# A change to a kernel

A Trainium2 kernel in Tile for eight cores. Each change is traced through the code before it is run; then its result is given, and at the end why.

## The inputs

From the reference program:

~~~python
D_MODEL = 1024
BATCH = 1
SEQ = 2048
DEPTH = 1
DEC_BATCH = 1
DEC_SEQ = 512
PAST_LEN = 128
N_META = 16
EPS = 1e-6
CONV_WIDTH = 3 * D_MODEL // 8
CONV_HEADS = 6
POOL_GROUPS = 4
POOL_WINDOWS = (2, 4, 8, 16)
POOL_WIDTH = 3 * D_MODEL // 8
POOL_GROUP_DIM = POOL_WIDTH // POOL_GROUPS
FOURIER_HEADS = 4
FOURIER_WIDTH = D_MODEL - CONV_WIDTH - POOL_WIDTH
FOURIER_HEAD_DIM = FOURIER_WIDTH // FOURIER_HEADS
MIX_WIDTH = CONV_WIDTH + POOL_WIDTH + FOURIER_WIDTH
IN_WIDTH = 3 * CONV_WIDTH + POOL_WIDTH + FOURIER_WIDTH
D_FF = -(-8 * D_MODEL // (3 * 256)) * 256
kernel_name = "hymba_conv_pool_fourier_encoder"
_drawn_inputs = setup_float32
def setup_float32(seed: int = 0) -> dict:
    key = jax.random.key(0)
    ks = jax.random.split(key, 16)
    f32 = jnp.float32
    nrm = lambda k, shape, s: jax.random.normal(k, shape, f32) * s
    return {
        "x_prompt": nrm(ks[0], (BATCH, SEQ, D_MODEL), 1.0),
        "x_sample": nrm(ks[1], (DEC_BATCH, DEC_SEQ, D_MODEL), 1.0),
        "meta_tokens": nrm(ks[2], (N_META, D_MODEL), 1.0),
        "norm1_g": 1.0 + nrm(ks[3], (DEPTH, D_MODEL), 0.02),
        "w_in": nrm(ks[4], (DEPTH, D_MODEL, IN_WIDTH), D_MODEL ** -0.5),
        "conv_w": nrm(ks[5], (DEPTH, 3, CONV_WIDTH), 3 ** -0.5),
        "pool_w": nrm(ks[6], (DEPTH, POOL_GROUPS, POOL_GROUP_DIM, POOL_GROUP_DIM), POOL_GROUP_DIM ** -0.5),
        "pool_scale": 1.0 + nrm(ks[7], (DEPTH, POOL_WIDTH), 0.1),
        "mix_g": 1.0 + nrm(ks[8], (DEPTH, MIX_WIDTH), 0.02),
        "w_out": nrm(ks[9], (DEPTH, MIX_WIDTH, D_MODEL), MIX_WIDTH ** -0.5),
        "norm2_g": 1.0 + nrm(ks[10], (DEPTH, D_MODEL), 0.02),
        "w_gate_up": nrm(ks[11], (DEPTH, D_MODEL, 2 * D_FF), D_MODEL ** -0.5),
        "w_down": nrm(ks[12], (DEPTH, D_FF, D_MODEL), D_FF ** -0.5),
        "final_g": 1.0 + nrm(ks[13], (D_MODEL,), 0.02),
    }
def setup_float32(seed=0):
    import zlib
    import numpy as np
    out = dict(_drawn_inputs(seed))
    spreads = {}
    factors = {'norm1_g': 2.941, 'mix_g': 3.879, 'norm2_g': 5.215, 'final_g': 2.739}
    for name, (base, spread) in spreads.items():
        noise = np.random.default_rng([zlib.crc32(name.encode()), seed]).standard_normal(out[name].shape)
        drawn = base * np.exp(spread * noise) if base else spread * noise
        out[name] = __import__('jax').numpy.asarray(drawn.astype(out[name].dtype))
    for name, factor in factors.items():
        out[name] = (out[name] * factor).astype(out[name].dtype)
    return out
def setup_inputs():
    return {k: jnp.asarray(v).astype(jnp.bfloat16) for k, v in setup_float32(0).items()}
~~~

## The kernel

This version passes the check below. Parts that the changes do not touch are left out, as marked.

~~~python
from contextlib import ExitStack
import ml_dtypes
import numpy as np
import concourse.bass as bass
from concourse import mybir
from concourse.libnrt import (
    TRN2_NUM_CORES_PER_NODE,
    PhysicalAddress,
    get_dma_mask_from_physical,
    logical_to_physical_core_id,
)
BF = mybir.dt.bfloat16
F32 = mybir.dt.float32
ACTF = mybir.ActivationFunctionType
ALU = mybir.AluOpType
D = 1024
LP, LS = 2064, 528
NP_, NS = 128, 32
# ... lines 19 to 24 stand in the diff
NDFF = 2816
# ... lines 26 to 73 stand in the diff
        return np.cos(ang) / np.sqrt(length), np.sin(ang) / np.sqrt(length)
    for r in range(8):
        k = NP_ * r + 1 + np.arange(KP)
        ks = NS * r + 1 + np.arange(KS)
        for s in range(8):
            c, q = cs(NP_ * s + 1 + np.arange(128), k, LP)
# ... lines 80 to 92 stand in the diff
def _head_tables():
    a = np.arange(64)
    ang = 2 * np.pi * ((a[:, None] * a[None, :]) % 64) / 64
    out = np.zeros((128, 3, 128))
    for h in range(2):
        s = slice(64 * h, 64 * h + 64)
        out[s, 0, s] = np.cos(ang) / 8
# ... lines 100 to 106 stand in the diff
    out = np.zeros((8, 128, 4, NB), np.float64)
    for r in range(8):
# ... lines 109 to 119 stand in the diff
            dst[j] = (0, NP_ * r + 16 + j)
            dst[NG + j] = (1, LP - 1 - NP_ * r - j)
        for j in range(NS):
            dst[NP_ + j] = (2, NS * r + 16 + j)
            dst[NG + NP_ + j] = (3, LS - 1 - NS * r - j)
        for g, win in enumerate((2, 4, 8, 16)):
            left, right = win // 2, win - 1 - win // 2
            full = np.zeros((K_IN + 384, NT))
            for o, (seg, n) in dst.items():
                last = (LP if seg < 2 else LS) - 1
                lo, hi = max(n - left, 0), min(n + right, last)
                for m in range(lo, hi + 1):
                    full[where[(seg, m)], o] = 1.0 / (hi - lo + 1)
                full[where[(seg, n)], o] -= 1.0
            assert not full[:K_IN].any()
            full = full[K_IN:]
            c = 0
            used = np.zeros_like(full)
            for q, o0, w in BANDS:
                out[r, :, g, c:c + w] = full[128 * q:128 * q + 128, o0:o0 + w]
                used[128 * q:128 * q + 128, o0:o0 + w] = 1
                c += w
            assert not (full * (1 - used)).any()
    return out
# ... lines 144 to 150 stand in the diff
    return np.concatenate(parts, axis=2).astype(ml_dtypes.bfloat16)
TS0 = 8 * 2 * KP
T00 = TS0 + 8 * 2 * KS
HD0 = T00 + 2 * KN
BD0 = HD0 + 384
TABW = BD0 + 4 * NB
NODE = TRN2_NUM_CORES_PER_NODE
POOL_PIECES = ((0, 0, 0, 96, 0), (1, 1, 0, 32, 96), (2, 1, 32, 64, 0), (3, 2, 0, 64, 64), (4, 2, 64, 32, 0), (5, 3, 0, 96, 32))
def kernel(tc, ins, outs):
    nc = tc.nc
    sync, gp, dve, act, pe = nc.sync, nc.gpsimd, nc.vector, nc.scalar, nc.tensor
    groups = [list(range(8))]
    x, xs = ins["x_prompt"][0], ins["x_sample"][0]
    meta = ins["meta_tokens"]
    w_in, w_out = ins["w_in"][0], ins["w_out"][0]
    w_gu, w_dn = ins["w_gate_up"][0], ins["w_down"][0]
    c_perm = nc.inline_tensor(_static_perm(), name="c_perm")
    c_edge = nc.inline_tensor(_edge_perm(), name="c_edge")
    c_tab = nc.inline_tensor(_mixer_tables(), name="c_tab")
    with ExitStack() as top:
        per = top.enter_context(tc.sbuf_pool(name="per", bufs=1))
        gup = top.enter_context(tc.sbuf_pool(name="gup", bufs=5))
        psp = top.enter_context(tc.psum_pool(name="psp", bufs=8))
        def ps_tile():
            return psp.tile([128, 512], F32, name="ps")
        early = ExitStack()
# ... lines 177 to 200 stand in the diff
        def rows(src, v, lo, hi, n):
# ... lines 202 to 231 stand in the diff
        tab = ea.tile([128, TABW], BF, name="tab")
# ... lines 233 to 252 stand in the diff
        g1 = per.tile([128, 8], F32, name="g1")
        dve.tensor_copy(g1[:], g1ps[:, 0:8])
        def spread():
# ... lines 256 to 274 stand in the diff
            return pairview(t, A_O, S_O, NP_, NS, 0)
        tps = []
# ... lines 277 to 283 stand in the diff
                    pe.matmul(tp[:, c0:c0 + w], T[i][0:n, 128 * k:128 * k + 128], p, start=(q == 0), stop=(q == len(moves) - 1))
        head = [ps_tile() for _ in range(4)]
        for part in ((0,), (1,)):
            for k in range(4):
                transpose(head[k], k, part)
        for k in range(8):
# ... lines 290 to 299 stand in the diff
            if k == 3:
                hl = e1.tile([128, 4, 2], BF, name="hl")
                hlb = e1.tile([128, 4, 2, 128], BF, name="hlb")
                gp.tensor_copy(hl[:, :, 0], ms[:])
                gp.tensor_tensor(hl[:, :, 1], ms[:], hl[:, :, 0], op=ALU.subtract)
                gp.tensor_copy(hlb[:], hl[:].unsqueeze(3).to_broadcast([128, 4, 2, 128]))
        for k in (4, 5, 6, 7):
            xf_main(k)
        rps = ps_tile()
# ... lines 309 to 322 stand in the diff
        act.copy(gcol[:], gps[:, 0:36])
        gmix, g2, gfin, pscale, cw = gcol[:, 0:8], gcol[:, 8:16], gcol[:, 16:24], gcol[:, 24:27], gcol[:, 27:36]
        def cin(t):
            return pairview(t, A_O, S_O, NP_ + 2, NS + 2, 1)
        def cpk(t):
            v = t[:, 0:328].rearrange("p (g c) -> p g c", g=2)
            return v[:, :, 0:130], v[:, :, 130:164]
        Ro = ea.tile([128, NT], F32, name="Ro")
        for o, i in zip(outview(Ro), inview(R)):
            gp.tensor_copy(o, i)
        Rc2 = ea.tile([128, 328], F32, name="Rc2")
        for o, i in zip(cpk(Rc2), cin(R)):
            dve.tensor_tensor(o, i, i, op=ALU.mult)
        s1.close()
        e2 = early.enter_context(tc.sbuf_pool(name="e2", bufs=2, reuse_waits="tile"))
        mixin = ea.tile([128, 8, NT], F32, name="mixin")
        def conv_mm(ps, w, t):
            (om, os_) = cpk(ps)
            for k in range(8):
                im, is_ = cin(xg[:, k])
                wk_ = w[:, k, 128 * t:128 * t + 128]
                pe.matmul(om, wk_, im, start=(k == 0), stop=False)
                pe.matmul(os_, wk_, is_, start=False, stop=(k == 7))
        ys = []
        for k in range(8):
            for o, i in zip(outview(xo[:, k]), inview(xT[:, k])):
                gp.tensor_copy(o, i)
        pxas = {}
        def conv_xa(t):
            pxas[t] = ps_tile()
            conv_mm(pxas[t], w_xa, t)
        def conv_tile(t):
            conv_xa(t)
            conv_rest(t)
        def conv_rest(t):
            pxa = pxas[t]
            v = e2.tile([128, 332], F32, name="v")
            dve.tensor_tensor(v[:, 0:328], pxa[:, 0:328], Rc2[:], op=ALU.mult)
            pgc = ps_tile()
            conv_mm(pgc, w_gc, t)
            dve.tensor_tensor(v[:, 0:328], pgc[:, 0:328], v[:, 0:328], op=ALU.mult)
            y = e2.tile([128, 2, 162], F32, name="y")
            act.activation(y[:], v[:, 0:328].rearrange("p (g c) -> p g c", g=2)[:, :, 1:163], ACTF.Copy, scale=cw[:, 3 + t:4 + t])
            pl = v[:].rearrange("p (g c) -> p g c", g=2)[:, :, 0:162]
            pr = v[:, 2:326].rearrange("p (g c) -> p g c", g=2)
            dve.scalar_tensor_tensor(y[:], pl, cw[:, t:t + 1], y[:], op0=ALU.mult, op1=ALU.add)
            dve.scalar_tensor_tensor(y[:], pr, cw[:, 6 + t:7 + t], y[:], op0=ALU.mult, op1=ALU.add)
            yr = ea.tile([128, NT], F32, name=f"yr{t}")
            om, os_ = outview(yr)
            rm, rs = outview(Ro)
            gp.tensor_tensor(om, y[:, :, 0:NP_], rm, op=ALU.mult)
            gp.tensor_tensor(os_, y[:, :, 130:162], rs, op=ALU.mult)
            ys.append(yr)
        conv_xa(0)
        rtps = ps_tile()
        TOK = ((0, 128), (B_O, 128), (F_IN, 96), (K_IN, 128), (K_IN + 128, 128), (K_IN + 256, 128))
        for q, (c0, w) in enumerate(TOK):
            for h in range(2):
                pe.matmul(rtps[0:w, q:q + 1], Rp[:, h, c0:c0 + w], ones[0:1, 0:1], start=(q + h == 0), stop=(q + h == 6))
        rt = ea.tile([128, 7], F32, name="rt")
        dve.tensor_copy(rt[:, 0:2], rtps[:, 0:2])
        dve.tensor_copy(rt[0:96, 2:3], rtps[0:96, 2:3])
        dve.tensor_copy(rt[:, 3:6], rtps[:, 3:6])
        dve.tensor_scalar(rt[:, 6:7], rt[:, 1:2], -1.0, None, op0=ALU.mult)
        pay = ea.tile([128, 768], BF, name="pay")
        dve.memset(pay[96:128, 512:768], 0.0)
        xa_s = ea.tile([128, 256], F32, name="xa_s")
        act.activation(xa_s[:], xab[:, 0:256], ACTF.Copy, scale=rt[:, 0:1])
        dve.scalar_tensor_tensor(pay[:, 0:256], xab[:, 256:512], rt[:, 1:2], xa_s[:], op0=ALU.mult, op1=ALU.add)
        act.activation(pay[0:96, 512:768], xd[0:96, 0:256], ACTF.Copy, scale=rt[0:96, 2:3])
        dve.scalar_tensor_tensor(pay[:, 256:512], xab[:, 256:512], rt[:, 6:7], xa_s[:], op0=ALU.mult, op1=ALU.add)
        rec = ea.tile([128, 8, 768], BF, name="rec")
        with tc.collective(replica_groups=groups, shared_outs=[rec[:]], sems=1) as cc:
# ... lines 396 to 402 stand in the diff
        for h in range(2):
            sync.dma_start(out=wout[:, :, 512 * h:512 * h + 512], in_=wo_src[:, :, 512 * h:512 * h + 512])
        gu_src = w_gu.rearrange("(k p) c -> p k c", p=128)
        gut = []
        def load_gu(i):
            t = gup.tile([128, 8, 512], BF, name="gu")
            if i < 5:
                dve.tensor_copy(t[0:1, 0, 0:512:256], pay[0:1, 0:2])
            sync.dma_start(out=t[:, :, 0:256], in_=gu_src[:, :, 256 * i:256 * i + 256])
            sync.dma_start(out=t[:, :, 256:512], in_=gu_src[:, :, NDFF + 256 * i:NDFF + 256 * i + 256])
            gut.append(t)
        for i in range(5):
            load_gu(i)
        conv_rest(0)
        xp = ea.tile([128, 3, 384], BF, name="xp")
# ... lines 418 to 424 stand in the diff
        dd = ea.tile([96, 4, NT], BF, name="dd")
        for g in range(4):
            ps = ps_tile()
            c = BD0 + g * NB
            for q, (k0, o0, w) in enumerate(BANDS):
                pe.matmul(ps[0:96, o0:o0 + w], xp[:, k0, 96 * g:96 * g + 96], tab[:, c:c + w],
                          start=(q == 0), stop=(q == len(BANDS) - 1))
                c += w
            (act.copy if g % 2 else dve.tensor_copy)(dd[:, g], ps[0:96, 0:NT])
        mixb = ea.tile([128, 8, NT], BF, name="mixb")
        def square(t):
            sqm = e2.tile([128, NT], F32, name="sqm", bufs=3)
            act.activation(sqm[:], mixin[:, t], ACTF.Square)
            return sqm
        def total(eng, sq):
            for s in sq[1:-1]:
                eng.tensor_tensor(sq[0][:], sq[0][:], s[:], op=ALU.add)
            out = e2.tile([128, NT], BF, name="sqt")
            eng.tensor_tensor(out[:], sq[0][:], sq[-1][:], op=ALU.add)
            return out
        def branch_norm(lo, hi, sqt, width):
            ps = ps_tile()
            pe.matmul(ps[:, 0:NT], ones[:, 0:128], sqt[:], start=True, stop=True)
            rr = ea.tile([128, NT], F32, name=f"rr{lo}")
            rstd(rr[:], ps[:, 0:NT], 1.0 / width)
            for t in range(lo, hi):
                dve.scalar_tensor_tensor(mixb[:, t], mixin[:, t], gmix[:, t:t + 1], rr[:], op0=ALU.mult, op1=ALU.mult)
        psq = []
        for j in range(3):
            ps = ps_tile()
            for h in range(2):
                q = 2 * j + h
                pe.matmul(ps[:, 0:NT], pw[:, q, :], dd[:, POOL_PIECES[q][1], :], start=(h == 0), stop=(h == 1))
            act.activation(mixin[:, 3 + j], ps[:, 0:NT], ACTF.Copy, scale=pscale[:, j:j + 1])
            psq.append(square(3 + j))
        def gate_b(t):
            ps = ps_tile()
            om, os_ = outview(ps)
            for k in range(8):
                im, is_ = inview(xg[:, k])
                w = w_gb[:, k, 128 * t:128 * t + 128]
                pe.matmul(om, w, im, start=(k == 0), stop=False)
                pe.matmul(os_, w, is_, start=False, stop=(k == 7))
            dve.tensor_tensor(mixin[:, t], ps[:, 0:NT], ys[t][:], op=ALU.mult)
        gate_b(0)
# ... lines 470 to 476 stand in the diff
            f0 = 128 * ft
            pe.matmul(ps[:, 0:2 * KN], rec[0:96, 0, 512 + f0:512 + f0 + 128], tab[0:96, T00:HD0], start=True, stop=False)
            for s in range(8):
                pe.matmul(ps[:, 0:KP], rec[:, s, f0:f0 + 128], tmv[:, s, 0:KP], start=False, stop=False)
# ... lines 481 to 487 stand in the diff
        gate_b(1)
        fsq = []
        for ft in range(2):
            ps = ps_tile()
            for q, c0 in ((0, 0), (1, KN)):
                for o0, w, cin0, tab_i in ((0, NP_, 15, (0, 2)), (NP_, NS, KP + 15, (0, 2)),
                                           (NG, NP_, 0, (0, 1)), (NG + NP_, NS, KP, (0, 1))):
                    pe.matmul(ps[:, o0:o0 + w], hv[:, tab_i[q], :], csd[:, ft, c0 + cin0:c0 + cin0 + w],
                              start=(q == 0 and o0 == 0), stop=(q == 1 and o0 == NG + NP_))
            act.copy(mixin[:, 6 + ft], ps[:, 0:NT])
            fsq.append(square(6 + ft))
        gate_b(2)
        fsq = total(dve, fsq)
        asq = total(dve, [square(t) for t in range(3)])
        h2 = per.tile([128, 8, NT], F32, name="h2")
        hg = per.tile([128, 8, NT], BF, name="hg")
        sq2 = per.tile([128, 4, NT], F32, name="sq2")
        wk2 = early.enter_context(tc.sbuf_pool(name="wk2", bufs=2))
        sq2b = per.tile([128, NT], BF, name="sq2b")
        pss = {j: ps_tile() for j in range(6)}
        def wo_mm(j, part):
            for k in part:
                pe.matmul(pss[j][:, 0:NT], wout[:, k, 128 * j:128 * j + 128], mixb[:, k], start=(k == 3), stop=(k == 2))
        def finish_h2(j):
            dve.tensor_tensor(h2[:, j], pss[j][:, 0:NT], xo[:, j], op=ALU.add)
            act.activation(hg[:, j], h2[:, j], ACTF.Copy, scale=g2[:, j:j + 1])
        def sq_h2(j):
            if j < 4:
                act.activation(sq2[:, j], h2[:, j], ACTF.Square)
            else:
                t = wk2.tile([128, NT], F32, name="sqj")
                act.activation(t[:], h2[:, j], ACTF.Square)
                dve.tensor_tensor(sq2[:, j - 4], sq2[:, j - 4], t[:], op=ALU.add)
            if j == 5:
                dve.tensor_tensor(sq2[:, 0], sq2[:, 0], sq2[:, 1], op=ALU.add)
            if j == 7:
                dve.tensor_tensor(sq2[:, 2], sq2[:, 2], sq2[:, 3], op=ALU.add)
                dve.tensor_tensor(sq2b[:], sq2[:, 0], sq2[:, 2], op=ALU.add)
        for j in range(6):
            wo_mm(j, (3, 4, 5))
            if j == 0:
                branch_norm(6, 8, fsq, 256)
            if j == 4:
                branch_norm(0, 3, asq, 384)
        for j in range(6):
            wo_mm(j, (6, 7))
        for j in range(6):
            wo_mm(j, (0, 1, 2))
            finish_h2(j)
        for j in range(3):
            sq_h2(j)
        for j in (6, 7):
            pss[j] = ps_tile()
            wo_mm(j, (3, 4, 5, 6, 7, 0, 1, 2))
            finish_h2(j)
            sq_h2(j - 3)
        for j in (5, 6, 7):
            sq_h2(j)
        early.close()
        late = top.enter_context(tc.sbuf_pool(name="late", bufs=1, reuse_waits="tile"))
        wk = top.enter_context(tc.sbuf_pool(name="wk", bufs=3, reuse_waits="tile"))
        wdn = late.tile([128, NF, D], BF, name="wdn")
        wd_src = w_dn.rearrange("(k p) c -> p k c", p=128)
        def load_dn(a, b):
            sync.dma_start(out=wdn[:, a:b, :], in_=wd_src[:, a:b, :])
        for i in range(5, NF // 2):
            load_dn(4 * (i - 5), min(4 * (i - 4), NF))
            load_gu(i)
        r2 = late.tile([128, NT], F32, name="r2")
        def norm2():
            ps = ps_tile()
            pe.matmul(ps[:, 0:NT], ones[:, 0:128], sq2b[:], start=True, stop=True)
            rstd(r2[:], ps[:, 0:NT], 1.0 / D)
        actT = late.tile([128, NF, NT], BF, name="actT")
        def swiglu(f, pg, pu):
            gs = wk.tile([128, NT], F32, name="gs")
            dve.tensor_tensor(gs[:], pg[:, 0:NT], r2[:], op=ALU.mult)
            sg = wk.tile([128, NT], BF, name="sg")
            act.activation(sg[:], gs[:], ACTF.Silu)
            us = wk.tile([128, NT], BF, name="us")
            dve.tensor_tensor(us[:], pu[:, 0:NT], r2[:], op=ALU.mult)
            dve.tensor_tensor(actT[:, f], sg[:], us[:], op=ALU.mult)
# ... lines 570 to 584 left out
        def ch(t, ci):
            if ci < 2:
                return t[:, NG * ci:NG * ci + 128]
            return t.rearrange("p (g c) -> p g c", g=2)[:, :, 128:NG]
        orecs = [late.tile([128, 8, D], BF, name=f"orec_{ci}") for ci in range(3)]
        with tc.collective(replica_groups=groups, shared_outs=[o[:, 1:8, :] for o in orecs], sems=10) as cc:
            for ci, n in enumerate((128, 128, 64)):
                h3 = late.tile([128, 8, 128], BF, name=f"h3_{ci}")
                sq3 = late.tile([128, 8, 128], BF, name=f"sq3_{ci}")
                for j in range(8):
                    ps = ps_tile()
                    acc_out = ps[:, 0:n]
# ... lines 597 to 601 left out
                    if ci == 0:
                        dve.tensor_tensor(h3f[:, 0:n], ps[:, 0:n], h2[:, j, 0:128], op=ALU.add)
                    elif ci == 1:
                        dve.tensor_tensor(h3f[:, 0:n][:, ::-1], ps[:, 0:n], h2[:, j, NG:NG + 128], op=ALU.add)
                    else:
                        dve.tensor_tensor(h3f[:, 0:32], ps[:, 0:32], h2[:, j, 128:NG], op=ALU.add)
                        dve.tensor_tensor(h3f[:, 32:64][:, ::-1], ps[:, 32:64], h2[:, j, NG + 128:NT], op=ALU.add)
                    act.activation(sq3[:, j, :n], h3f[:, :n], ACTF.Square)
                    dve.tensor_scalar(h3[:, j, :n], h3f[:, :n], gfin[:, j:j + 1], None, op0=ALU.mult)
# ... lines 611 to 614 left out
                rstd(rr[0:n], rp[0:n, 0:1], 1.0 / D)
                ob = orecs[ci][:, 0, :]
                tp = [ps_tile(), ps_tile()]
                for j in range(8):
                    pe.matmul(tp[j // 4][0:n, 128 * (j % 4):128 * (j % 4) + 128], h3[:, j, :n], idt, start=True, stop=True)
                act.activation(ob[0:n, 0:512], tp[0][0:n, :], ACTF.Copy, scale=rr[0:n])
                dve.tensor_scalar(ob[0:n, 512:1024], tp[1][0:n, :], rr[0:n], None, op0=ALU.mult)
                cuts, s0 = (((0, 64, 128), 0), ((0, 32, 64, 96, 128), 2), ((0, 16, 32, 48, 64), 6))[ci]
                to_root(tc, cc, cc.sems[s0:], orecs[ci], cuts)
                emit_out(nc, outs, orecs[ci], ci, pid == 0)
def to_root(tc, cc, sems, orec, cuts):
    n = cuts[-1]
    pieces = [(sems[i], cuts[i], cuts[i + 1]) for i in range(len(cuts) - 1)]
    for arm in tc.SwitchCoreId([mybir.EngineType.Pool], n=NODE):
        rank = arm.logical % 8
        root = logical_to_physical_core_id(arm.logical - rank, arm.node_id_4, trn_type="TRN2")
        if rank:
            pa = PhysicalAddress.from_phys(root, node_id=arm.node_id_4)
            for sem, p0, p1 in pieces:
                cc.remote_dma(orec[p0:p1, rank, :], orec[p0:p1, 0, :], remote_sem=sem, pid=pa.pnc, routing_id=pa.rid,
                              dma_engine_mask=get_dma_mask_from_physical(arm.pa.phys, root))
        else:
            total = 0
            for r in range(1, 8):
                src = logical_to_physical_core_id(arm.logical + r, arm.node_id_4, trn_type="TRN2")
                total += bin(get_dma_mask_from_physical(src, root)).count("1")
            cc.wait_entry_barrier(synchronizes=[orec[0:n, 1:8, :]])
            for sem, p0, p1 in pieces:
                cc.wait_inc(sem, total, acquire=[orec[p0:p1, 1:8, :]])
def emit_out(nc, outs, orec, ci, root):
# ... lines 645 to 648 left out
    if ci == 0:
        rows = o0[0:1024, :].rearrange("(r p) d -> p r d", p=128)
        for p in (0, 64):
            store(sync, rows[p:p + 64], orec[p:p + 64])
    elif ci == 1:
        rows = o0[1024:2048, :].rearrange("(r p) d -> p r d", p=128)
        for p in (0, 32, 64, 96):
            store(sync, rows[p:p + 32], orec[p:p + 32, ::-1, :])
# ... lines 657 to 663 left out
~~~

## The check

Each version is built for the chip and then run in the instruction-level simulator with its race detector on. The run must end, and the outputs must be finite and agree with the reference within bounds. A version can fail by a data race, a semaphore race, a deadlock, NaN or inf, wrong values, a read of memory that it has not written, or a refusal by the build. The simulator fills memory that was never written with NaN and refuses most reads of bytes that still belong to an earlier tile. Tile gives a tile its slot at its first write; tiles of one tag take their slots in the order in which the code first writes them, while other ready work may be reordered; a deadlock over slots is found when the kernel is built. The race detector takes semaphore waits and drains, with what follows from them, as order. Queue order serves between TensorE's matmuls and transposes, except in the row-tile case below; on another engine it does not order a compute instruction's write after an earlier compute instruction's read, whatever the distance. It also counts as data races, when nothing orders them, two engines on one PSUM bank and 32-partition quadrant, reads included; two matmuls from different row tiles of one tiling mode into one bank and quadrant; and two Pool instructions in which different Q7 cores both read or both write the same 16 partitions, the cores being counted from each operand's start partition. A wait on an engine's compute instruction covers its earlier compute instructions. Most reads of SBUF or PSUM bytes last written under another tensor's name are refused, padding included.

## Change 1, to the kernel above

~~~diff
--- before.py
+++ after.py
@@ -19,6 +19,7 @@
 KP, KS = 143, 47
 KN = KP + KS
 XW = 484
+XC = 488
 NT = 2 * (NP_ + NS)
 NG = NP_ + NS
 EPS = 1e-6
@@ -26,48 +27,48 @@
 NF = NDFF // 128
 def input_shard_spec():
     return {}
-A_IN, B_IN, S_IN, U_IN, F_IN = 0, 150, 293, 340, 387
-A_O, B_O, S_O, U_O = 15, 157, 301, 347
+A_IN, S_IN, U_IN, B_IN, F_IN = 0, 150, 197, 244, 387
+A_O, S_O, U_O, B_O = 15, 158, 204, 251
 LEFT = [1025 + i for i in range(15)]
 LEFT_S = [257 + i for i in range(15)]
+SA_R, SB_R, AR_R, M2_R, N2 = 0, 54, 101, 108, 123
+AL_R, BU_R, BL_R, M3_R, LP_R, LS_R, N3 = 0, 15, 22, 30, 46, 61, 76
+T2_OUT = ((0, 143, 101), (101, 419, 64))
+T3_OUT = ((165, 0, 15), (180, 244, 7), (187, 379, 40))
+EW = 227
 def _static_perm():
     ident = np.eye(128)
-    p2 = np.zeros((128, 7 + 8 + 39 + 40 + 82))
-    for m in range(7):
-        p2[79 + m, m] = 1
-    for m in range(8):
-        p2[93 - m, 7 + m] = 1
-    for m in range(39):
-        p2[m, 15 + m] = 1
-    for m in range(40):
-        p2[78 - m, 54 + m] = 1
-    for m in range(17):
-        p2[m, 94 + m] = 1
-    for m in range(32):
-        p2[78 - m, 94 + 17 + m] = 1
-    for m in range(31):
-        p2[94 + m, 94 + 49 + m] = 1
-    return np.concatenate([ident, ident[::-1], p2], axis=1).astype(ml_dtypes.bfloat16)
-PI, PJ, P2 = 0, 128, 256
-PW = 256 + 176
-T2_OUT = ((0, 143, 7), (7, 285, 8), (15, 301, 39), (54, 347, 40), (94, 402, 82))
-T3_OUT = ((0, 0, 15), (15, 150, 7), (22, 293, 8), (30, 340, 7), (37, 387, 15))
+    return np.concatenate([ident, ident[::-1]], axis=1).astype(ml_dtypes.bfloat16)
 def _edge_perm():
-    out = np.zeros((8, 59, 52), np.float32)
+    out = np.zeros((8, 128, EW), np.float32)
     for r in range(8):
-        for m in range(15):
-            out[r, m if r else 44 + m, m] = 1
-            out[r, 15 + m if r else 44 + m, 37 + m] = 1
-        for m in range(8):
-            out[r, 22 + m if r else 51 + m, 22 + m] = 1
-        for m in range(7):
+        def s_up(n):
+            i = n - 1 - NS * r
             if r:
-                out[r, 36 - m, 15 + m] = 1
-                out[r, 43 - m, 30 + m] = 1
+                return SA_R + i
+            return SA_R + n - 16 if n >= 16 else M2_R + n - 1
+        def s_down(n):
+            base = 472 - NS * r if r else 465
+            return SB_R + n - 16 - base if n < LS else None
+        def a_left(n):
+            return AL_R + n - 1 - NP_ * r if r else M3_R + n
+        cols2 = [AR_R + m for m in range(7)]
+        cols2 += [s_up(8 + NS * r + c) for c in range(47)]
+        cols2 += [s_down(534 - NS * r - c) for c in range(47)]
+        cols2 += [s_up(1 + NS * r + m) for m in range(32)]
+        cols2 += [s_down(527 - NS * r - m) for m in range(32)]
+        cols3 = [a_left(1 + NP_ * r + m) for m in range(15)]
+        cols3 += [BU_R + 6 - m if r else None for m in range(7)]
+        cols3 += [BL_R + 7 - m for m in range(8)]
+        cols3 += [LP_R + m for m in range(15)] + [LS_R + m for m in range(15)] + [M3_R, None]
+        for c, row in enumerate(cols2 + cols3):
+            if row is not None:
+                out[r, row, c] = 1
     return out.astype(ml_dtypes.bfloat16)
+PI, PJ = 0, 128
 def _dft_tables():
     tm = np.zeros((8, 128, 8, 2 * KP), np.float64)
-    ts = np.zeros((8, 64, 8, 2 * KS), np.float64)
+    ts = np.zeros((8, 96, 8, 2 * KS), np.float64)
     t0 = np.zeros((8, 128, 2 * KN), np.float64)
     def cs(n, kk, length):
         ang = 2 * np.pi * ((n[:, None] * kk[None, :]) % length) / length
@@ -80,13 +81,13 @@
             tm[r, :, s, :KP], tm[r, :, s, KP:] = c, q
             n = NS * s + 1 + np.arange(32)
             c, q = cs(np.concatenate([n, LS - n]), ks, LS)
-            ts[r, :, s, :KS], ts[r, :, s, KS:] = c, q
-        t0[r, :64, KP:KN] = ts[r, :, 0, :KS]
-        t0[r, :64, KN + KP:] = ts[r, :, 0, KS:]
-        rows = 64 + np.array(list(range(15)) + [30])
+            ts[r, 32:, s, :KS], ts[r, 32:, s, KS:] = c, q
+        t0[r, :96, KP:KN] = ts[r, :, 0, :KS]
+        t0[r, :96, KN + KP:] = ts[r, :, 0, KS:]
+        rows = np.array(list(range(15)) + [30])
         c, q = cs(np.array(LEFT + [0]), k, LP)
         t0[r, rows, :KP], t0[r, rows, KN:KN + KP] = c, q
-        rows = 64 + np.array(list(range(15, 30)) + [30])
+        rows = np.array(list(range(15, 30)) + [30])
         c, q = cs(np.array(LEFT_S + [0]), ks, LS)
         t0[r, rows, KP:KN], t0[r, rows, KN + KP:] = c, q
     return tm, ts, t0
@@ -100,7 +101,7 @@
         out[s, 1, s] = np.sin(ang) / 8
         out[s, 2, s] = -np.sin(ang) / 8
     return out.astype(ml_dtypes.bfloat16)
-BANDS = ((0, 0, 128), (1, 113, 15), (1, NG, NG), (2, NP_, NS), (2, NG + 98, 62))
+BANDS = ((0, 0, 128), (1, 113, 15), (1, 128, 32), (2, 160, 128), (1, 160, 19), (1, 288, 32))
 NB = sum(w for _, _, w in BANDS)
 K_IN = 7
 def _band_tables():
@@ -109,11 +110,11 @@
         where = {}
         for c in range(A_IN, B_IN):
             where[(0, 1 + NP_ * r + c - A_IN)] = c
-        for c in range(B_IN, S_IN):
+        for c in range(B_IN, F_IN):
             where[(1, 2070 - NP_ * r - (c - B_IN))] = c
         for c in range(S_IN, U_IN):
             where[(2, 8 + NS * r + c - S_IN)] = c
-        for c in range(U_IN, F_IN):
+        for c in range(U_IN, B_IN):
             where[(3, 534 - NS * r - (c - U_IN))] = c
         dst = {}
         for j in range(NP_):
@@ -144,7 +145,7 @@
 def _mixer_tables():
     tm, ts, t0 = _dft_tables()
     tsf = np.zeros((8, 128, 8 * 2 * KS), np.float32)
-    tsf[:, :64] = ts.reshape(8, 64, -1)
+    tsf[:, :96] = ts.reshape(8, 96, -1)
     hd = np.broadcast_to(_head_tables().astype(np.float32).reshape(1, 128, 384), (8, 128, 384))
     parts = [tm.astype(np.float32).reshape(8, 128, -1), tsf, t0.astype(np.float32), hd,
              _band_tables().reshape(8, 128, -1)]
@@ -177,24 +178,23 @@
         ea = early.enter_context(tc.sbuf_pool(name="early", bufs=1))
         s1 = ExitStack()
         e1 = s1.enter_context(tc.sbuf_pool(name="e1", bufs=1))
-        perm = per.tile([128, PW], BF, name="perm")
+        perm = per.tile([128, 256], BF, name="perm")
         idt = perm[:, PI:PI + 128]
-        edge = e1.tile([59, 52], BF, name="edge")
+        edge = e1.tile([128, EW], BF, name="edge")
         T = [e1.tile([128, D], BF, name=f"T{i}") for i in range(4)]
         g1row = e1.tile([8, 128], BF, name="g1row")
         gains = e1.tile([36, 128], BF, name="gains")
+        pid = nc.partition_id()
         sync.dma_start(out=perm[:], in_=c_perm[:, :])
-        gp.dma_start(out=T[2][94:109, :], in_=x[1009:1024, :])
-        gp.dma_start(out=T[2][109:124, :], in_=xs[241:256, :])
-        gp.dma_start(out=T[2][124:125, :], in_=meta[0:1, :])
-        gp.dma_start(out=T[3][44:59, :], in_=meta[1:16, :])
-        act.dma_start(out=g1row[:], in_=ins["norm1_g"][0].rearrange("(j p) -> j p", p=128))
+        gp.dma_start(out=T[2][M2_R:N2, :], in_=meta[1:16, :])
+        gp.dma_start(out=T[3][M3_R:LP_R, :], in_=meta[0:16, :])
+        gp.dma_start(out=T[3][LP_R:LS_R, :], in_=x[1009:1024, :])
+        gp.dma_start(out=T[3][LS_R:N3, :], in_=xs[241:256, :])
         ones = per.tile([128, 512], BF, name="ones")
         dve.memset(ones[:], 1.0)
         warm = ps_tile()
         for _ in range(12):
             pe.matmul(warm[:], ones[:, 0:128], ones[:], start=True, stop=True)
-        pid = nc.partition_id()
         first = pid > 0
         def off(v, lo, hi):
             return nc.s_assert_within(v, lo, hi, skip_runtime_bounds_check_because="the core index is 0..7, which gives exactly this range")
@@ -202,30 +202,25 @@
             return src[bass.ds(off(v, lo, hi), n), :]
         sync.dma_start(out=T[0][:], in_=rows(x, pid * 128, 0, 896, 128))
         act.dma_start(out=T[1][:], in_=rows(x, 1920 - pid * 128, 1024, 1920, 128))
-        sync.dma_start(out=T[2][0:39, :], in_=rows(xs, pid * 32, 0, 224, 39))
-        act.dma_start(out=T[2][39:79, :], in_=rows(xs, 472 - pid * 32, 248, 472, 40))
-        sync.dma_start(out=T[3][0:15, :], in_=rows(x, pid * 128 - first * 15, 0, 881, 15))
-        act.dma_start(out=T[3][15:30, :], in_=rows(xs, pid * 32 - first * 15, 0, 209, 15))
-        sync.dma_start(out=T[2][79:86, :], in_=rows(x, pid * 128 + 128, 128, 1024, 7))
-        act.dma_start(out=T[2][86:94, :], in_=rows(x, 1912 - pid * 128, 1016, 1912, 8))
+        sync.dma_start(out=T[2][SA_R:SB_R, :], in_=rows(xs, pid * 32 - first * 15, 0, 209, 54))
+        act.dma_start(out=T[2][SB_R:AR_R, :], in_=rows(xs, 465 + first * 7 - pid * 32, 248, 465, 47))
+        sync.dma_start(out=T[2][AR_R:M2_R, :], in_=rows(x, pid * 128 + 128, 128, 1024, 7))
+        act.dma_start(out=T[3][BL_R:M3_R, :], in_=rows(x, 1912 - pid * 128, 1016, 1912, 8))
+        sync.dma_start(out=T[3][AL_R:BU_R, :], in_=rows(x, pid * 128 - first * 15, 0, 881, 15))
         gp.dma_start(out=edge[:], in_=c_edge[bass.ds(pid, 1), :, :].rearrange("o p c -> (o p) c"))
-        gp.dma_start(out=T[3][30:37, :], in_=rows(x, 2041 + first * 7 - pid * 128, 1152, 2041, 7))
-        gp.dma_start(out=T[3][37:44, :], in_=rows(xs, 505 + first * 7 - pid * 32, 288, 505, 7))
+        gp.dma_start(out=T[3][BU_R:BL_R, :], in_=rows(x, 2041 + first * 7 - pid * 128, 1152, 2041, 7))
+        act.dma_start(out=g1row[:], in_=ins["norm1_g"][0].rearrange("(j p) -> j p", p=128))
+        win_src = w_in.rearrange("(k p) c -> p k c", p=128)
+        win = ea.tile([128, 8, 1408], BF, name="win")
+        dve.tensor_copy(win[0:1, 0, 0:1408:352], T[0][0:1, 0:4])
+        w_f, w_xa, w_gc, w_p = win[:, :, 0:256], win[:, :, 256:640], win[:, :, 640:1024], win[:, :, 1024:1408]
+        for t, c in ((w_f, 1536), (w_xa, 0), (w_gc, 768)):
+            sync.dma_start(out=t, in_=win_src[:, :, c:c + t.shape[2]])
         for row, n, src in ((0, 8, ins["mix_g"][0]), (8, 8, ins["norm2_g"][0]),
                             (16, 8, ins["final_g"]), (24, 3, ins["pool_scale"][0])):
-            gp.dma_start(out=gains[row:row + n, :], in_=src.rearrange("(j p) -> j p", p=128))
-        gp.dma_start(out=gains[27:36, :], in_=ins["conv_w"][0].rearrange("t (j p) -> (t j) p", p=128))
-        win_src = w_in.rearrange("(k p) c -> p k c", p=128)
-        def load_win(name, lo, hi, after=None):
-            t = ea.tile([128, 8, hi - lo], BF, name=name)
-            if after is not None:
-                dve.tensor_copy(t[0:1, 0, 0:2], after[0:1, 0:2])
-            sync.dma_start(out=t[:], in_=win_src[:, :, lo:hi])
-            return t
-        w_f = load_win("w_f", 1536, 1792, g1row)
-        w_xa = load_win("w_xa", 0, 384, T[0])
-        w_gc = load_win("w_gc", 768, 1152, T[0])
-        w_p = load_win("w_p", 1152, 1536, T[0])
+            sync.dma_start(out=gains[row:row + n, :], in_=src.rearrange("(j p) -> j p", p=128))
+        sync.dma_start(out=gains[27:36, :], in_=ins["conv_w"][0].rearrange("t (j p) -> (t j) p", p=128))
+        sync.dma_start(out=w_p, in_=win_src[:, :, 1152:1536])
         epst = per.tile([128, 1], F32, name="epst")
         dve.memset(epst[:], EPS)
         act.preload_act_table_set("abs_reciprocal_sqrt_and_small")
@@ -233,20 +228,19 @@
         gp.dma_start(out=tab[:], in_=c_tab[bass.ds(pid, 1), :, :].rearrange("o p c -> (o p) c"))
         pw = ea.tile([96, 6, 128], BF, name="pw")
         dve.memset(pw[:], 0.0)
-        for q, g, c, n, o in POOL_PIECES:
-            dve.tensor_copy(pw[0:1, q, o:o + 2], T[0][0:1, 0:2])
+        dve.tensor_copy(pw[0:1].rearrange("p (a b) c -> p a (b c)", b=2)[:, :, 0:256:240], T[0][0:1, 0:6].rearrange("p (a b) -> p a b", b=2))
         for q, g, c, n, o in POOL_PIECES:
             sync.dma_start(out=pw[:, q, o:o + n], in_=ins["pool_w"][0][g, :, c:c + n])
         def rstd(out, mean_sq, scale):
             n = out.shape[0]
             act.activation(out, mean_sq, ACTF.Abs_reciprocal_sqrt, bias=epst[0:n], scale=scale)
-        nrow = (128, 128, 125, 59)
+        nrow = (128, 128, N2, N3)
         ms = e1.tile([128, 4], F32, name="ms")
         dve.memset(ms[:], 0.0)
         junk = e1.tile([128, D], BF, name="junk")
         junk2 = e1.tile([128, D], BF, name="junk2")
         dve.tensor_tensor_reduce(junk2[:], T[0][:], T[0][:], 1.0 / D, 0.0, ALU.mult, ALU.add, ms[:, 0:1])
-        for i in (3, 1, 2):
+        for i in (1, 3, 2):
             act.activation(junk[:nrow[i], :], T[i][:nrow[i], :], ACTF.Square, scale=1.0 / 32, accum_out=ms[:nrow[i], i:i + 1])
         g1ps = ps_tile()
         pe.matmul(g1ps[:, 0:8], g1row[:], idt[0:8, 0:8], start=True, stop=True)
@@ -256,19 +250,19 @@
             yield 0, 128, perm[:, PI:PI + 128], A_O, 128
             yield 1, 128, perm[:, PJ:PJ + 128], B_O, 128
             for p0, c0, w in T2_OUT:
-                yield 2, 125, perm[0:125, P2 + p0:P2 + p0 + w], c0, w
+                yield 2, N2, edge[0:N2, p0:p0 + w], c0, w
             for p0, c0, w in T3_OUT:
-                yield 3, 59, edge[:, p0:p0 + w], c0, w
+                yield 3, N3, edge[0:N3, p0:p0 + w], c0, w
         moves = list(spread())
-        xT = ea.tile([128, 8, XW], BF, name="xT")
-        xg = ea.tile([128, 8, XW], BF, name="xg")
+        xT = ea.tile([128, 8, XC], BF, name="xT")
+        xg = ea.tile([128, 8, XC], BF, name="xg")
         xo = per.tile([128, 8, NT], BF, name="xo")
         def outview(t, c0=0):
             return (t[:, c0:c0 + NT].rearrange("p (g c) -> p g c", g=2)[:, :, 0:NP_],
                     t[:, c0:c0 + NT].rearrange("p (g c) -> p g c", g=2)[:, :, NP_:NG])
         def pairview(t, c_main, c_side, main, side, lead):
             m0, s0 = c_main - lead, c_side - lead
-            m = t[:, m0:m0 + 284].rearrange("p (g c) -> p g c", g=2)[:, :, 0:main]
+            m = t[:, m0:m0 + 472].rearrange("p (g c) -> p g c", g=2)[:, :, 0:main]
             s = t[:, s0:s0 + 92].rearrange("p (g c) -> p g c", g=2)[:, :, 0:side]
             return m, s
         def inview(t):
@@ -277,7 +271,7 @@
         xab = ps_tile()
         def xf_main(k):
             for c0, o in ((0, 0), (B_O, 256)):
-                pe.matmul(xab[:, o:o + 256], xg[:, k, c0:c0 + 128], w_f[:, k, :], start=(k == 0 and o == 0), stop=(k == 7 and o == 256))
+                pe.matmul(xab[:, o:o + 256], xg[:, k, c0:c0 + 128], w_f[:, k], start=(k == 0 and o == 0), stop=(k == 7 and o == 256))
         def transpose(tp, k, part):
             for q, (i, n, p, c0, w) in enumerate(moves):
                 if i in part:
@@ -290,10 +284,10 @@
             tp = head[k] if k < 4 else ps_tile()
             transpose(tp, k, (2, 3) if k < 4 else (0, 1, 2, 3))
             if k in (1, 3, 5, 7):
-                act.copy(xT[:, k, :], tp[:, 0:XW])
+                act.copy(xT[:, k, 0:XW], tp[:, 0:XW])
             else:
-                dve.tensor_copy(xT[:, k, :], tp[:, 0:XW])
-            dve.tensor_scalar(xg[:, k, :], xT[:, k, :], g1[:, k:k + 1], None, op0=ALU.mult)
+                dve.tensor_copy(xT[:, k, 0:XW], tp[:, 0:XW])
+            dve.tensor_scalar(xg[:, k, 0:XW], xT[:, k, 0:XW], g1[:, k:k + 1], None, op0=ALU.mult)
             tps.append(tp)
             if k >= 4:
                 xf_main(k - 4)
@@ -309,14 +303,14 @@
         for q, (i, n, p, c0, w) in enumerate(moves):
             for h in range(2):
                 pe.matmul(rps[:, c0:c0 + w], hlb[0:n, i, h, :], p, start=(q + h == 0), stop=(q == len(moves) - 1 and h == 1))
-        R = ea.tile([128, XW], F32, name="R")
-        rstd(R[:], rps[:, 0:XW], 1.0)
+        R = ea.tile([128, XC], F32, name="R")
+        rstd(R[:, 0:XW], rps[:, 0:XW], 1.0)
         Rp = ea.tile([1, 2, XW], BF, name="Rp")
-        dve.tensor_copy(Rp[:, 0], R[0:1, :])
-        dve.tensor_tensor(Rp[:, 1], R[0:1, :], Rp[:, 0], op=ALU.subtract)
+        dve.tensor_copy(Rp[:, 0], R[0:1, 0:XW])
+        dve.tensor_tensor(Rp[:, 1], R[0:1, 0:XW], Rp[:, 0], op=ALU.subtract)
         xd = ps_tile()
         for k in range(8):
-            pe.matmul(xd[0:96, 0:256], xg[:, k, F_IN:F_IN + 96], w_f[:, k, :], start=(k == 0), stop=(k == 7))
+            pe.matmul(xd[0:96, 0:256], xg[:, k, F_IN:F_IN + 96], w_f[:, k], start=(k == 0), stop=(k == 7))
         gps = ps_tile()
         pe.matmul(gps[:, 0:36], gains[:], idt[0:36, 0:36], start=True, stop=True)
         gcol = per.tile([128, 36], F32, name="gcol")
@@ -396,7 +390,9 @@
             (sem,) = cc.sems
             inc = cc.remote_dma_broadcast_einops(rec[:], pay[:], remote_sem=sem, repeat="R p f -> S p R f")
             cc.wait_inc(sem, inc, acquire=[rec[:]])
-        w_gb = load_win("w_gb", 384, 768, pay)
+        w_gb = ea.tile([128, 8, 384], BF, name="w_gb")
+        dve.tensor_copy(w_gb[0:1, 0, 0:2], pay[0:1, 0:2])
+        sync.dma_start(out=w_gb[:], in_=win_src[:, :, 384:768])
         wout = ea.tile([128, 8, D], BF, name="wout")
         dve.tensor_copy(wout[0:1, 0, 0:1024:512], pay[0:1, 0:2])
         wo_src = w_out.rearrange("(k p) c -> p k c", p=128)
@@ -418,7 +414,7 @@
         for q in range(3):
             ps = ps_tile()
             for k in range(8):
-                pe.matmul(ps[:, 0:384], xg[:, k, K_IN + 128 * q:K_IN + 128 * q + 128], w_p[:, k, :], start=(k == 0), stop=(k == 7))
+                pe.matmul(ps[:, 0:384], xg[:, k, K_IN + 128 * q:K_IN + 128 * q + 128], w_p[:, k], start=(k == 0), stop=(k == 7))
             act.activation(xp[:, q], ps[:, 0:384], ACTF.Copy, scale=rt[:, 3 + q:4 + q])
         conv_tile(1)
         conv_tile(2)
@@ -470,7 +466,7 @@
         psq = total(gp, psq)
         csd = ea.tile([128, 2, 2 * KN], BF, name="csd")
         tmv = tab[:, 0:TS0].rearrange("p (s c) -> p s c", s=8)
-        tsv = tab[0:64, TS0:T00].rearrange("p (s c) -> p s c", s=8)
+        tsv = tab[0:96, TS0:T00].rearrange("p (s c) -> p s c", s=8)
         hv = tab[:, HD0:BD0].rearrange("p (s c) -> p s c", s=3)
         for ft in range(2):
             ps = ps_tile()
@@ -481,7 +477,7 @@
                 pe.matmul(ps[:, KN:KN + KP], rec[:, s, 256 + f0:256 + f0 + 128], tmv[:, s, KP:], start=False, stop=False)
             sv = ps[:, 0:2 * KN].rearrange("p (g c) -> p g c", g=2)[:, :, KP:KN]
             for s in range(1, 8):
-                pe.matmul(sv, rec[0:64, s, 512 + f0:512 + f0 + 128],
+                pe.matmul(sv, rec[0:96, s, 512 + f0:512 + f0 + 128],
                           tsv[:, s, :].rearrange("p (g c) -> p g c", g=2), start=False, stop=(s == 7))
             (act.copy if ft else dve.tensor_copy)(csd[:, ft], ps[:, 0:2 * KN])
         branch_norm(3, 6, psq, 384)
~~~

### Trace

1. Hunks, in order:
   - Constants: `XC = 488` is added, `XW = 484` stays.
   - The column map becomes A, S, U, B, F at 0, 150, 197, 244, 387. Row maps for T[2] (`N2 = 123`) and T[3] (`N3 = 76`) are new.
   - `T2_OUT`, `T3_OUT`, `EW = 227`: the P2 permutation moves into `_edge_perm`.
   - `_dft_tables`: sample rows move to 32..95, left rows to 0..30.
   - `BANDS` and `where` follow the new map.
   - Loads: DMA rows of T[2], T[3] and `edge`, and the queue of the `gains` loads; one `win` tile replaces w_f, w_xa, w_gc and w_p.
   - `pw` gets one strided guard copy.
   - `spread`, xT, xg, R: width XC, written over 0:XW. `pairview` spans 472.
   - `w_gb` is inlined; `tsv` and the rec reads use 96 rows.

2. Rows of T[2] and T[3]. T[2] receives 0..54 (SA), 54..101 (SB), 101..108 (AR), 108..123 (M2), so all of 0..122 is written. T[3] receives 0..15, 15..22, 22..30, 30..46, 46..61 and 61..76. The squares use `nrow = (128, 128, N2, N3)`, so they read only these rows.

3. Do the edge indices reach the right rows?
   - `s_up` on core 3 with n = 8 + 96 gives row 7. The DMA starts at xs row 96 - 15 = 81, so row 7 is sample 88 = n - 16.
   - `s_down` on core 0 at n = 527 gives 54 + 527 - 16 - 465 = 100, the last SB row. At n = 534 it returns None, a zero column.
   - On core 7 at n = 264 it gives 54, the first SB row.
   - The list lengths are 7 + 47 + 47 + 32 + 32 = 165 and 15 + 7 + 8 + 15 + 15 + 2 = 62, total 227 = EW. These agree.

4. DFT rows. F columns are 15 left main, 15 left sample, meta 0, a zero column, then 32 up and 32 down: 96. Left rows 0..14 and 30, and 15..29 and 30, match `t0`; sample rows 32..95 match `ts[r, 32:]`. In `ts`, rows 0..31 are zero, so `rec[0:96, s, ...]` adds only finite values times zero; pay rows 0..95 are written from `xd[0:96]`. This agrees.

5. Bands, with window 16.
   - A: `j` reads columns j..j+15 after subtracting 7, up to 142: block 0, plus block 1 for j of 113 and above.
   - S: 143..189, block 1.
   - B: 237+j..252+j, so block 1 for j up to 18 (19 columns) and block 2 up to 379.
   - U: 190..236, block 1.

   The six bands cover this, and the outputs 0..319 are all written. The first has `start`, which clears the bank's bits; each later one overwrites where the bit is clear and adds where it is set, as the Trainium skill's PSUM page says. The asserts hold.

6. Views. Main: 15 and 251 differ by 236 = 472/2. Side: 158 and 204 differ by 46 = 92/2. The slice 15..487 fits XC = 488. With lead 0 the elements used end at 378, with lead 1 at 379, so columns 484..487 are never touched.

7. `win` and `pw`. `w_f`, `w_xa`, `w_gc` and `w_p` take 256 + 3 × 384 = 1408 columns of `win`. The guard copy touches 0, 352, 704 and 1056, one in each part, and each part is then filled by a DMA. In `pw`, the guard hits 0 and 240 of each 256 pair; the pieces at o = 96, 64 and 32 in the odd halves all reach past 112 within their half, so each has a touched element. All operands are SBUF on partition 0 of one quadrant.

8. Space. `win` equals the four tiles it replaces; `edge` grows from 104 to 454 bytes, `perm` shrinks from 864 to 512, and xT and xg grow by 64 bytes each. `tab` loses 4 × 43 columns. Growth is small.

9. Is every column of the transposed PSUM tile written before it is copied out? `moves` gives, per k:
   - i = 0: 15..143 (`A_O`, 128)
   - i = 1: 251..379 (`B_O`, 128)
   - i = 2: (0, 143, 101) gives 143..244; (101, 419, 64) gives 419..483
   - i = 3: (165, 0, 15) gives 0..15; (180, 244, 7) gives 244..251; (187, 379, 40) gives 379..419

   The union is 0..483 exclusive, so columns 0..482. The old entry `(94, 402, 82)` reached 402 + 82 = 484, since its table carried two zero columns at the end. The new list stops one short.

10. The reader: `dve.tensor_copy(xT[:, k, 0:XW], tp[:, 0:XW])` with XW = 484, so column 483 is included. Could another write reach that column? `pe.matmul(tp[:, c0:c0 + w], ...)` over `moves` is the writer, and `start` only clears bits, never data. For k = 0, tp is `head[0]`. First writes in code order are `warm`, then `g1ps`, then the head tiles; with `bufs=8` the first eight tiles can take fresh banks, so head[0] has a bank of which column 483 was never written. Were a slot the one `warm` filled, the bytes would belong to an earlier tile, which is refused as well.

11. The same hole recurs: `act.copy(xT[:, k, 0:XW], tp[:, 0:XW])` for odd k, and `rstd(R[:, 0:XW], rps[:, 0:XW], 1.0)`, since `rps` is filled from the same `moves`. Does the value reach an output? F reads `F_IN:F_IN + 96` = 387..482, pool blocks end at 391, and conv ends at 379, so column 483 feeds nothing but its own copies. It is a harmless value, but the read itself is one that the check counts.

12. Order of the other moved loads. `edge`, `g1row` and `gains` are written by DMAs into named tiles and read by matmuls on those tiles, so Tile supplies the waits. `pid` is now defined before its first use. `w_gb` is touched from `pay` and then loaded, as its old helper did.

13. Weighing. Layout, tables, bands and weights agree. The one fault is column 483: the output list covers 483 columns while the copies still take XW = 484. It is met on every schedule and every core, at the first copy out of the transposed tiles, long before any output. NaN might be the form in which it shows, but the cause is a read of PSUM that nothing wrote. The forecast is a failure by a read of unwritten memory.

Verdict before the run: it reads memory that it has not written, or goes out of bounds (chance of passing: 5 in 100).

### Result

The version read memory that it had not written, or went out of bounds.

~~~text
concourse.bass_interp.WorkerFailure: Worker process crashed during simulation: 1 (exit code 1), 2 (exit code 1), 3 (exit code 1), 4 (exit code 1), 5 (exit code 1), 6 (exit code 1), 7 (exit code 1), 8 (exit code 1)
Worker 1 raised RuntimeError: Attempt to read data for psum tensor ps_195 (id: 4) accessed memory that's partially uninitialized
(The other workers' errors are in this exception's `raised`, and on stderr.)
~~~

## Trying a fix

Steps 9 and 10 found this fault. The message's `ps_195` is a PSUM tensor read while partly unwritten: the moves fill columns 0..482, while `XW = 484` makes the copies, and `rstd` on `rps`, take 483 too. The width must match the new map.

~~~diff
--- before.py
+++ after.py
@@ -19,5 +19,5 @@
 KP, KS = 143, 47
 KN = KP + KS
-XW = 484
+XW = 483
 XC = 488
 NT = 2 * (NP_ + NS)
~~~

With `XW = 483` every copy out of `tp` and the `rstd` of `rps` end at column 482, which the moves write. The F block ends there as well, 387 + 96 = 483, and the paired views touch nothing past 379. `Rp` now has rows of odd length, which two-byte elements allow. No tile grows. A fault in the layout or a race that the first stop hid remains the main risk, though the recount of tables and loads found none. Chance of passing: 88 in 100.

The patched version passed the check.

The pass confirms that the unwritten column was the only fault the check had met. The patch cures it: no copy takes a column that the moves leave out, and no order is added. It gives up nothing of the change, since column 483 fed no result, and `Rp` loses one column that no matmul reads. The one constant serves the copies of `tp` and `rstd` on `rps` alike; the patched version was not run on a chip.

## Why change 1 failed

The check's rule decides: a read of PSUM bytes that nothing wrote under that tensor's name is refused, whether or not a result uses them. Before the change `(94, 402, 82)` reached column 483 through zero columns at the end of its table. Only the checker objects: on a chip the copy would return whatever that bank held, and no later result uses the column. That was not run.

The trace in hindsight. Steps 9 and 10 decided it, and step 11 found the same hole in `rps` and showed that the column reaches no output. The recounts hold: 165 + 62 = 227 edge columns, 96 F columns, 354 band columns against 397 before, and 402 + 82 = 484 in the old table. The result settles the doubt of step 10 whether anything had written all the columns of the tile read; the message does not show which tile was first. No second fault showed, and the patched version, which changes only the width `XW`, passed.

To carry over. When a change rebuilds the list of column ranges that matmuls write into a PSUM tile, add up their union and compare it with the width that the later copy reads, counting padding columns that the old list wrote as zeros.
